# A change to a kernel

A Trainium2 kernel in raw Bass. Each change is traced through the code before it is run; then its result is given, and at the end why.

## The inputs

From the reference program:

~~~python
D_MODEL = 2048
BATCH = 1
SEQ = 256
DEPTH = 1
GLA_HEADS = 4
GLA_DK = 128
GLA_DV = 256
GLA_RANK = 16
GLA_GATE_TEMP = 16.0
GLA_CHUNK = 64
GLA_K = GLA_HEADS * GLA_DK
GLA_V = GLA_HEADS * GLA_DV
MOBA_HEADS = 8
MOBA_HD = 128
MOBA_W = MOBA_HEADS * MOBA_HD
MOBA_BLOCK = 256
MOBA_TOPK = 3
MOBA_QCHUNK = 32
IN_SIZES = (GLA_K, GLA_K, GLA_V, GLA_V, GLA_RANK, MOBA_W, MOBA_W, MOBA_W, D_MODEL, D_MODEL)
IN_WIDTH = sum(IN_SIZES)
FFN_DIM = 5632
CONV_WIDTH = 3
N_MOD = 6
EPS = 1e-6
kernel_name = "hybrid_gla_moba_convffn_block"
_drawn_inputs = setup_inputs
def setup_inputs(seed: int = 0) -> dict:
    key = jax.random.key(seed)
    ks = jax.random.split(key, 20)
    D, L = D_MODEL, DEPTH
    def w(k, shape, fan_in, s=1.0):
        return jax.random.normal(k, shape, jnp.float32) * (s * fan_in ** -0.5)
    def gain(k, shape):
        return 1.0 + 0.05 * jax.random.normal(k, shape, jnp.float32)
    return {
        "x": jax.random.normal(ks[0], (BATCH, SEQ, D), jnp.float32),
        "c": jax.random.normal(ks[1], (BATCH, D), jnp.float32),
        "w_ada": w(ks[2], (L, D, N_MOD * D), D, 0.5),
        "b_ada": 0.02 * jax.random.normal(ks[3], (L, N_MOD * D), jnp.float32),
        "g_pre_mix": gain(ks[4], (L, D)),
        "w_in": w(ks[5], (L, D, IN_WIDTH), D),
        "w_alpha_up": w(ks[6], (L, GLA_RANK, GLA_K), GLA_RANK),
        "b_alpha": 0.1 * jax.random.normal(ks[7], (L, GLA_K), jnp.float32),
        "g_gla_head": gain(ks[8], (L, GLA_DV)),
        "w_gla_out": w(ks[9], (L, GLA_V, D), GLA_V),
        "w_moba_out": w(ks[10], (L, MOBA_W, D), MOBA_W),
        "w_o": w(ks[11], (L, D, D), D),
        "g_post_mix": gain(ks[12], (L, D)),
        "g_pre_ffn": gain(ks[13], (L, D)),
        "w_up": w(ks[14], (L, D, 2 * FFN_DIM), D),
        "w_conv": w(ks[15], (L, CONV_WIDTH, 2 * FFN_DIM), CONV_WIDTH),
        "b_conv": 0.02 * jax.random.normal(ks[16], (L, 2 * FFN_DIM), jnp.float32),
        "w_down": w(ks[17], (L, FFN_DIM, D), FFN_DIM),
        "g_post_ffn": gain(ks[18], (L, D)),
    }
def setup_inputs(seed=0):
    import zlib
    import numpy as np
    out = dict(_drawn_inputs(seed))
    spreads = {}
    factors = {'b_alpha': 4.361,
     'g_gla_head': 4.412,
     'g_post_mix': 3.842,
     'g_pre_ffn': 2.85,
     'b_conv': 7.648,
     'g_post_ffn': 4.078}
    for name, (base, spread) in spreads.items():
        noise = np.random.default_rng([zlib.crc32(name.encode()), seed]).standard_normal(out[name].shape)
        drawn = base * np.exp(spread * noise) if base else spread * noise
        out[name] = __import__('jax').numpy.asarray(drawn.astype(out[name].dtype))
    for name, factor in factors.items():
        out[name] = (out[name] * factor).astype(out[name].dtype)
    return out
~~~

## The kernel

This version passes the check below. Parts that the changes do not touch are left out, as marked.

~~~python
import concourse.bass as bass
from concourse import mybir
from contextlib import ExitStack
F32 = mybir.dt.float32
F32R = mybir.dt.float32r
U8 = mybir.dt.uint8
ALU = mybir.AluOpType
ACT = mybir.ActivationFunctionType
AX = mybir.AxisListType
ds = bass.ds
P = 128
KB = 1024
def layer_kernel(nc, x, c, w_ada, b_ada, g_pre_mix, w_in, w_alpha_up, b_alpha, g_gla_head, w_gla_out,
                 w_moba_out, w_o, g_post_mix, g_pre_ffn, w_up, w_conv, b_conv, w_down, g_post_ffn, out):
    TOK, D = x.shape[1], x.shape[2]
    TT = TOK // P
    KT = D // P
    FFN = w_down.shape[1]
    FT = FFN // P
    RANK, GLA_K = w_alpha_up.shape[1], w_alpha_up.shape[2]
    DV = g_gla_head.shape[1]
    HEADS = GLA_K // P
    GLA_V = HEADS * DV
    MOBA_W = w_moba_out.shape[1]
    EPS = 1e-6
    SCALE = float(P) ** -0.5
    GATE_TEMP = 16.0
    CW = 2048
    C_GQ, C_GK, C_GV = 0, GLA_K, 2 * GLA_K
    C_GR = C_GV + GLA_V
    C_LOW = C_GR + GLA_V
    C_MQ = C_LOW + RANK
    C_MK, C_MV = C_MQ + MOBA_W, C_MQ + 2 * MOBA_W
    C_GA = C_MQ + 3 * MOBA_W
# ... lines 35 to 41 stand in the diff
    W_UP = W_WO + KT
    W_DOWN = W_UP + 4 * UP_ITERS
    GATE_CB = [list(range(8)), list(range(7, -1, -1))] * 2
    GATE_PAIR = [[0, 1, 2, 0, 1, 2, 0, 1], [1, 0, 2, 1, 0, 2, 1, 0]] * 2
    def gate_at(w):
        q, s = divmod(w if w < W_LOW else w - 1, 8)
        return q, s
    def gate_copied(q, s):
        return (q == 0 and s < 5) or (q == 1 and s < 3)
    def gate_stays(q, s):
        return q < 3 and s > 4
    def copies_through(q, s):
        return sum(gate_copied(a, b) for a in range(4) for b in range(8) if (a, b) <= (q, s))
    def adds_through(q, s):
        return sum(not gate_copied(a, b) and not gate_stays(a, b) for a in range(4) for b in range(8) if (a, b) <= (q, s))
    WIDE_FROM, WIDE_TO = 8, 68
    def unit_slot(u):
        return (2, 3, 0, 1)[u % 4] if WIDE_FROM <= u < WIDE_TO else u % 2
    def unit_fills(u):
        return sum(unit_slot(v) == unit_slot(u) for v in range(u + 1))
    def last_in_slot(u):
        return max((v for v in range(u) if unit_slot(v) == unit_slot(u)), default=-1)
    UNITS_3 = {25: 1, 26: 1, 27: 1, 28: 2, 29: 2, 30: 2, 31: 2, 32: 1}
    UNITS_H = [2, 1, 1, 1, 1, 1, 1, 2, 2, 2, 2, 2]
    UNITS_L = [2, 1, 1, 1, 1, 1, 1, 2, 2, 1, 0, 0]
    UNITS_M = [1] * 13 + [2] + [1] * 2
    assert sum(UNITS_3.values()) + (HEADS - 1) * sum(UNITS_H) + sum(UNITS_L) + sum(UNITS_M) == 6 * KT
    M_SH1, M_SC1, M_GT1, M_SH2, M_SC2, M_GT2 = range(6)
    PART_COL = [M_SH2 * D, M_SH2 * D + 1024, M_SC2 * D, M_SC2 * D + 1024, M_GT1 * D, M_GT1 * D + 1024, M_GT2 * D, M_GT2 * D + 1024]
    MERGE = [(0, 0, 0), (0, 1, 0), (1, 0, 0), (0, 0, 1), (1, 1, 0), (0, 1, 1), (1, 0, 1), (1, 1, 1),
# ... lines 72 to 83 left out
    with ctx:
        base = -(-nc.sbuf_base // 64) * 64
        def at(name, kb, shape, dt=F32):
            return nc.alloc_sbuf_tensor_at(name, [P] + shape, dt, offset=base + int(kb * KB))
        def sem(name):
            return ctx.enter_context(nc.semaphore(name))
        raw = at("raw", 0, [4, CW])
        lo = at("lo", 0, [4, CW], F32R)
        hi = at("hi", 32, [4, CW], F32R)
        hT = at("hT", 64, [KT, 2 * TOK], F32R)
        xT = at("xT", 64, [KT, 2 * TOK])
        og_om = at("og_om", 64, [16, 2 * TOK], F32R)
        yo = at("yo", 64, [TT, D])
        junk3 = at("junk3", 80, [4, 512])
        NCOL = 96 + 66 + 352
        cols = at("cols", 96, [NCOL])
        ident = at("ident", 98.25, [P])
        ones = at("ones", 98.75, [P])
        mods = at("mods", 99.25, [6, KT])
        ccol = at("ccol", 99.625, [KT])
        scol = at("scol", 99.6875, [KT])
        stat = at("stat", 99.75, [48])
        eps = at("eps", 99.9375, [1])
        modsf = mods[:, :, :].rearrange("p m k -> p (m k)")
        GA = at("GA", 100, [2, TT, D])
        junk = at("junk", 100, [D])
        yt = at("yt", 100, [TT, D])
        h32b = at("h32b", 116, [4, 4, P])
        junk2 = at("junk2", 124, [4, 512])
        diag = at("diag", 204.5, [TT, P])
        G2 = at("G2", 100, [D])
        cv = at("cv", 108, [2, TOK])
        ub = at("ub", 110, [2, TOK])
        up = at("up", 112, [2, TOK + 2])
        asp = at("asp", 116, [4, 2 * TOK], F32R)
        xn = at("xn", 132, [TT, D])
        zabs = at("zabs", 132, [TT, GLA_K])
        zmin = at("zmin", 136, [TT, GLA_K])
# ... lines 122 to 127 stand in the diff
        ada2 = at("ada2", 140, [2, 1024])
        ada = at("ada", 148, [2, 1024])
        maskf = at("maskf", 156, [8, P])
        acc_a = at("acc_a", 156, [1024])
        adar = at("adar", 160, [8, 1024])
        h32 = at("h32", 192, [4, TOK])
        rows = at("rows", 196, [6, P])
        walpha = at("walpha", 199, [GLA_K])
        tri = at("tri", 203, [P])
        bT = at("bT", 160, [HEADS, TOK])
        tri_back = at("tri_back", 146, [P])
        eb = at("eb", 165, [2, TOK])
        Mb = at("Mb", 168, [2, TOK])
        A = at("A", 170, [3, P])
        ot = at("ot", 171.5, [2, TOK])
        C = at("C", 173.5, [P])
        ssb = at("ssb", 175.5, [2, 2 * TOK])
        pT = at("pT", 179.5, [2, 3 * P])
        qk = at("qk", 182.5, [2, TOK])
        grt = at("grt", 184.5, [2, TOK])
        tg = at("tg", 186.5, [2, TOK])
        mqk = at("mqk", 188.5, [2, 2, TOK])
        vmv = at("vmv", 192.5, [TT, 512])
        tmp = at("tmp", 196.5, [2, 2, TOK])
        acc_b = at("acc_b", 200.5, [1024])
        causal = at("causal", 204.5, [2 * TOK])
        mask8 = at("mask8", 206.5, [8, P], U8)
        side8 = at("side8", 207.5, [2, P], U8)
        mT = at("mT", 160, [KT, 2 * TOK], F32R)
        G1 = at("G1", 192, [D])
        aT = at("aT", 160, [FT, TOK])
        ps = ctx.enter_context(nc.psum_tensor("ps", [P, 8, 512], F32))
        COL_PRE1, COL_PRE2, COL_GH, COL_CONV = 96, 128, 160, 162
        COL_CB = COL_CONV + 3 * 2 * FT
        def sems(names):
            return [sem(n) for n in names.split()]
        c_in, x_in, rows_in, gate_in, xr_in, bias_in, g1_in, g2_in = sems("c_in x_in rows_in gate_in xr_in bias_in g1_in g2_in")
        arr = sems("arr0 arr1 arr2 arr3")
        unit_in = sems("unit_in0 unit_in1 unit_in2 unit_in3 unit_in4 unit_in5 unit_in6 unit_in7")
        ada_in = sems("ada_in0 ada_in1 ada_in2 ada_in3")
        hi_done, lo_done, used = sems("hi_done lo_done used")
        pool_step, dve_step, act_step, conv_step = sems("pool_step dve_step act_step conv_step")
        unit_done, ada_used, acc_zero, mod_done, mods_ready, part_read = sems(
            "unit_done ada_used acc_zero mod_done mods_ready part_read")
# ... lines 172 to 176 left out
        low_x, low_ready, z_done, z_abs, z_ln, la_ready, tri_done, bT_ready = sems(
            "low_x low_ready z_done z_abs z_ln la_ready tri_done bT_ready")
# ... lines 179 to 225 left out
        def _(sp):
            def fill(w, dst, src):
                sp.dma_start(dst, src).then_inc(arr[w % 4], 16)
            def grid(w, n):
                return raw[:, w % 4, :].rearrange("p (k n) -> p k n", n=n)
# ... lines 231 to 234 left out
            def load_head(I, n):
                w = W_HEAD + HEAD_N * I + n
                if n < 2:
                    dst = raw[:, w % 4, :].rearrange("p (k two n) -> p k two n", two=2, n=P)
# ... lines 239 to 245 left out
            def load_row(w, src, kt):
                for j in range(2):
                    fill(w, raw[:, w % 4, 1024 * j:1024 * (j + 1)], src[:, kt, 1024 * j:1024 * (j + 1)])
# ... lines 249 to 257 left out
            for w in range(W_HEAD):
                if w >= 4:
                    sp.wait_ge(used, w - 3)
                if w == W_LOW:
# ... lines 262 to 293 left out
            with sp.Fori(0, FT // 4) as i:
                for n in range(4):
                    w = W_DOWN + n
                    sp.wait_ge(used, 4 * i + w - 3)
                    for j in range(2):
                        fill(w, raw[:, w % 4, 1024 * j:1024 * (j + 1)], wdn[:, ds(4 * i + n, 1), 1024 * j:1024 * (j + 1)])
# ... lines 300 to 307 left out
        def _(pool):
# ... lines 309 to 341 left out
            made(pool.memset(tri_back[:, :], 1.0 / GATE_TEMP))
            made(pool.affine_select(out=tri_back[:, :], in_=tri_back[:, :], compare_op=ALU.is_ge, fill=0.0, base=0,
                                    pattern=[[-1, P]], channel_multiplier=1))
            for u in range(8 * KT):
# ... lines 346 to 354 left out
                if u == 6 * KT + 2:
# ... lines 356 to 358 left out
                    pool.tensor_copy(hi[:, W_UP % 4, :], raw[:, W_UP % 4, :]).then_inc(hi_done, 1)
# ... lines 360 to 369 left out
        def _(act):
            steps = [0]
            def link(ins):
                steps[0] += 1
                ins.then_inc(act_step, 1)
                act.wait_ge(act_step, steps[0])
            def split_hi(w):
                act.wait_ge(arr[w % 4], fills(w))
                act.activation(hi[:, w % 4, :], raw[:, w % 4, :], ACT.Copy).then_inc(hi_done, 1)
# ... lines 379 to 389 left out
            act.dma_start(walpha[0:RANK, :], w_alpha_up[0]).then_inc(gate_in, 16)
            act.dma_start(walpha[RANK:RANK + 1, :], b_alpha).then_inc(gate_in, 16)
# ... lines 392 to 398 left out
            act.activation(cols[:, 0:426], ps[:, 0, 0:426], ACT.Copy).then_inc(cols_read, 1)
            act.activation(cols[:, 426:NCOL], ps[:, 1, 0:NCOL - 426], ACT.Copy).then_inc(cols_read, 1)
            act.wait_ge(cols_read, 1)
            act.activation(cols[:, COL_GH:COL_GH + 2], cols[:, COL_GH:COL_GH + 2], ACT.Copy, scale=0.5).then_inc(cols_read, 1)
            act.wait_ge(dve_step, 1)
            for tt in range(TT):
                act.activation(xn[:, tt, :], xn[:, tt, :], ACT.Copy, scale=stat[:, 2 + tt:3 + tt]).then_inc(xn_ready, 1)
            for b in range(8):
                act.wait_ge(xt_done, b + 1)
                two = ps[:, (b + 2) % 8, :].rearrange("p (k t) -> p k t", k=2)
                act.activation(xT[:, 2 * b:2 * b + 2, TOK:TOK + P], two[:, :, 0:P], ACT.Copy)
                act.activation(xT[:, 2 * b:2 * b + 2, TOK + P:], two[:, :, P:2 * P][:, :, ::-1], ACT.Copy).then_inc(xt_read, 1)
            def h_part(q):
                act.wait_ge(mods_ready, q + 1)
                act.wait_ge(h_ready, 2 * q)
                for j in range(2):
                    k = 4 * q + j
                    ins = act.activation(h32[:, j, :], xT[:, k, TOK:], ACT.Identity,
                                         bias=mods[:, M_SH1, k:k + 1], scale=mods[:, M_SC1, k:k + 1])
                ins.then_inc(h_act, 1)
                act.wait_ge(h_act, q)
                act.activation(hT[:, 4 * q:4 * q + 2, 0:TOK], h32[:, 0:2, :], ACT.Copy).then_inc(h_hi, 1)
                act.wait_ge(h_dve, q)
                act.activation(hT[:, 4 * q + 2:4 * q + 4, 0:TOK], h32[:, 2:4, :], ACT.Copy).then_inc(h_hi, 1)
            for w in range(3):
                split_hi(w)
            def gate_out(w):
                q, s = gate_at(w)
                if w != W_LOW and gate_copied(q, s):
                    cb, pair = GATE_CB[q][s], GATE_PAIR[q][s]
                    act.wait_ge(used, w + 1)
                    act.activation(GA[:, cb // 4, :, 512 * (cb % 4):512 * (cb % 4 + 1)], ps[:, 2 * pair:2 * pair + 2, :],
                                   ACT.Copy).then_inc(gate_copy, 1)
            for w in range(W_HEAD):
                if 0 < w < W_LOW:
                    gate_out(w - 1)
                if w < W_LOW and w % 8 == 6:
                    h_part(w // 8 + 1)
                split_hi(w + 3)
# ... lines 438 to 443 stand in the diff
                    act.wait_ge(z_abs, 1)
                    link(act.activation(zabs[:, :, :], zabs[:, :, :], ACT.Exp, scale=-1.0))
                    act.activation(zabs[:, :, :], zabs[:, :, :], ACT.Ln, bias=1.0).then_inc(z_ln, 1)
            def tail(prev, n):
                if n == 0:
                    for hd in range(2):
                        act.wait_ge(pt_done, 2 * prev + hd + 1)
                        act.activation(pT[:, hd, :], ps[:, 6 + hd, 0:3 * P], ACT.Copy).then_inc(ptc_done, 1)
                    act.wait_ge(evac, 5 * prev + 5)
                    act.activation(tg[:, :, :], grt[:, :, :], ACT.Tanh, scale=0.5).then_inc(tanh_done, 1)
                if n == 2:
                    t = om_tile(2 * prev)
                    act.wait_ge(pv_done, prev + 1)
                    if om_tile(2 * prev) >= 8:
                        act.wait_ge(ada_used, WIDE_TO)
                    act.activation(oo[:, t:t + 2, :], ps[:, 6:8, 0:TOK], ACT.Copy).then_inc(om_f, 1)
            def token_major(prev):
                act.wait_ge(rr_ready, prev + 1)
                for t in range(TT):
                    act.activation(ot[:, t, :], ps[:, 4, DV * t:DV * (t + 1)], ACT.Copy, scale=stat[:, 14 + t:15 + t]).then_inc(ot_done, 1)
            def branch_hi(chunk):
                cs = slice(4 * chunk, 4 * chunk + 4)
                act.activation(og_om[:, cs, 0:TOK], oo[:, cs, :], ACT.Copy).then_inc(oo_hi, 1)
            for I in range(HEADS):
                for n in range(HEAD_N):
                    w = W_HEAD + HEAD_N * I + n
                    if I and n == 0:
                        token_major(I - 1)
                    if I == HEADS - 1 and n == HEAD_N - 1:
# ... lines 473 to 477 left out
                    if n in (1, 3, 5, 9, 11):
# ... lines 479 to 481 left out
                        if g == 0:
                            if I:
                                act.wait_ge(evac, 5 * I - 1)
                            act.activation(tmp[:, 0, 0, :], ps[:, b, TOK:], ACT.Copy, scale=SCALE).then_inc(cross, 1)
                            act.activation(tmp[:, 0, 1, :], ps[:, b + 1, TOK:], ACT.Copy).then_inc(cross, 1)
                        elif g == 3:
                            act.activation(vmv[:, :, :], ps[:, b:b + 2, :], ACT.Copy).then_inc(vm_evac, 1)
                        else:
# ... lines 490 to 492 left out
                            act.activation(tmp[:, slot, :, :], ps[:, b:b + 2, TOK:], ACT.Copy).then_inc(cross, 1)
# ... lines 494 to 496 left out
                    if n == 3:
                        act.wait_ge(gram_done, 9 * I + 2)
                        act.activation(A[:, 1, :], ps[:, 5, 0:P], ACT.Copy).then_inc(a01_done, 1)
# ... lines 500 to 522 left out
            def merged_hi(cb):
# ... lines 524 to 526 left out
                act.activation(mT[:, 4 * cb:4 * cb + 4, 0:P], four[:, :, 0:P], ACT.Copy)
                act.activation(mT[:, 4 * cb:4 * cb + 4, P:TOK], four[:, :, P:TOK][:, :, ::-1], ACT.Copy).then_inc(mt_hi, 1)
# ... lines 529 to 566 left out
            def h2_round(b):
# ... lines 568 to 572 left out
                act.activation(hT[:, k0:k0 + 4, P * tt:P * (tt + 1)], h32b[:, slot, :, :], ACT.Copy).then_inc(h2_hi, 1)
# ... lines 574 to 609 left out
            def up_tasks(i, g, slots):
# ... lines 611 to 613 left out
                act.activation(cv[:, :, :], ps[:, 2 * g:2 * g + 2, TOK:], ACT.Copy).then_inc(cross5, 1)
# ... lines 615 to 622 left out
            def act_hi(kt, k):
                act.activation(asp[:, k, 0:TOK], aT[:, ds(kt, 1), :], ACT.Copy).then_inc(a_hi, 1)
            def up_pass(i, last=False, tasks=(1, 3)):
                for n in range(4):
# ... lines 627 to 633 left out
                    act.activation(hi[:, w % 4, :], raw[:, w % 4, :], ACT.Copy).then_inc(hi_done, 1)
            up_pass(0, tasks=(2, 3))
            with act.Fori(1, UP_ITERS - 1) as i:
                up_pass(i)
            up_pass(UP_ITERS - 1, True)
            def down_step(i, n, split):
                w = W_DOWN + n
                act.wait_ge(used, 4 * i + w + 1)
                act_hi(4 * i + n + 4, n)
                if split:
                    act.wait_ge(arr[(w + 3) % 4], 32 * i + fills(w + 3))
                    act.activation(hi[:, (w + 3) % 4, :], raw[:, (w + 3) % 4, :], ACT.Copy).then_inc(hi_done, 1)
            with act.Fori(0, FT // 4 - 1) as i:
                for n in range(4):
                    down_step(i, n, True)
            split_hi(W_DOWN + FT - 1)
            for tt in range(TT):
                for b in range(4):
                    y_square(1, tt, b)
                y_root(1, tt)
        @block.vector
        def _(dve):
            steps = [0]
            def link(ins, wait=True):
                ins.then_inc(dve_step, 1)
                steps[0] += 1
                if wait:
                    linked()
                return steps[0]
            def linked(k=None):
# ... lines 664 to 669 stand in the diff
                dve.wait_ge(unit_in[u % 8], 16 * (u // 8) + 16)
                a = acc0[:, q % 2, :, :].rearrange("p m n -> p (m n)")
                if t == 0:
                    ins = dve.tensor_scalar(a, adar[:, u % 8, :], scol[:, 0:1], None, ALU.mult)
                else:
                    dve.wait_ge(unit_done, u)
                    ins = dve.scalar_tensor_tensor(a, adar[:, u % 8, :], scol[:, t:t + 1], a, ALU.mult, ALU.add)
                ins.then_inc(unit_done, 1)
            ada_count = [0]
            def ada_unit():
                u = ada_count[0]
                ada_count[0] += 1
                part, t = divmod(u, KT)
                acc = acc_b if part in (1, 3, 5) else acc_a
                dve.wait_ge(ada_in[unit_slot(u)], 16 * unit_fills(u))
                if t == 0 and part < 4:
                    if part >= 2:
                        dve.wait_ge(mod_done, 4 + part - 1)
                    ins = dve.tensor_scalar(acc[:, :], unit_buffer(u), scol[:, 0:1], None, ALU.mult)
                else:
                    if t == 0:
                        dve.wait_ge(bias_in, 16 * (part - 3))
                    dve.wait_ge(ada_used, u)
                    ins = dve.scalar_tensor_tensor(acc[:, :], unit_buffer(u), scol[:, t:t + 1], acc[:, :], ALU.mult, ALU.add)
                ins.then_inc(ada_used, 1)
            def zero_acc(part):
                dve.memset((acc_b if part == 5 else acc_a)[:, :], 0.0).then_inc(acc_zero, 1)
            def shift_and_scale(q):
                qs = slice(4 * q, 4 * q + 4)
                dve.wait_ge(mod_done, q + 1)
                link(dve.tensor_tensor(mods[:, M_SH1:M_SC1 + 1, qs], ps[:, 6, 8 * q:8 * q + 8].rearrange("p (m k) -> p m k", m=2),
                                       cols[:, 0:2 * KT].rearrange("p (m k) -> p m k", m=2)[:, :, qs], ALU.add))
                dve.scalar_tensor_tensor(mods[:, M_SC1, qs], mods[:, M_SC1, qs], 1.0, cols[:, COL_PRE1 + 4 * q:COL_PRE1 + 4 * q + 4],
                                         ALU.add, ALU.mult).then_inc(mods_ready, 1)
                dve.wait_ge(mods_ready, q + 1)
            def h_scale(q):
                for j in range(2, 4):
                    k = 4 * q + j
                    ins = dve.tensor_scalar(h32[:, j, :], xT[:, k, TOK:], mods[:, M_SC1, k:k + 1], mods[:, M_SH1, k:k + 1], ALU.mult, ALU.add)
                ins.then_inc(h_dve, 1)
            def h_lo(q):
                for j in range(2):
                    ks = slice(4 * q + 2 * j, 4 * q + 2 * j + 2)
                    dve.wait_ge(h_hi, 2 * q + j - 1)
                    dve.tensor_tensor(hT[:, ks, TOK:], h32[:, 2 * j:2 * j + 2, :], hT[:, ks, 0:TOK].bitcast(F32), ALU.subtract).then_inc(h_ready, 1)
# ... lines 715 to 719 left out
            link(dve.reciprocal(stat[:, 2:4], stat[:, 2:4]))
# ... lines 721 to 724 left out
            def first_h(j):
                for k in (2 * j, 2 * j + 1):
                    ins = dve.tensor_scalar(h32[:, k, :], xT[:, k, TOK:], mods[:, M_SC1, k:k + 1], mods[:, M_SH1, k:k + 1], ALU.mult, ALU.add)
                link(ins)
                ks = slice(2 * j, 2 * j + 2)
                link(dve.tensor_copy(hT[:, ks, 0:TOK], h32[:, ks, :]))
                dve.tensor_tensor(hT[:, ks, TOK:], h32[:, ks, :], hT[:, ks, 0:TOK].bitcast(F32), ALU.subtract).then_inc(h_ready, 1)
# ... lines 732 to 741 left out
            def spread(t, offset, step, p, last=1):
                half = 2 ** (p - 1)
                return bass.AP(tensor=t.tensor, offset=t.offset + offset, ap=[list(t.ap[0]), [step, 2], [2 * half, P // (2 * half)], [last, half]])
            def level_decay(I, p):
                v, e = bT[:, I, :], eb[:, p % 2, :]
                if p >= 2:
                    dve.wait_ge(level_ready, 8 * I + p - 1)
                if p == 0:
                    dve.tensor_tensor(e[:, 0:P], v[:, P - 1:P].to_broadcast([P, P]), v[:, 0:P], ALU.subtract)
                    last = dve.tensor_copy(e[:, P:2 * P], v[:, P:2 * P])
                else:
                    half = 2 ** (p - 1)
                    dve.tensor_tensor(spread(e, 0, half, p), spread(v, half - 1, P + 1, p, 0), spread(v, 0, P + half, p), ALU.subtract)
                    last = dve.tensor_tensor(spread(e, P, half, p), spread(v, P, half - P, p), spread(v, P + half, -P - 1, p, 0), ALU.subtract)
                last.then_inc(e_ready, 1)
            def first_decays(I):
                level_decay(I, 0)
                level_decay(I, 1)
            def gate_out(w):
                q, s = gate_at(w)
                if w != W_LOW and not gate_copied(q, s) and not gate_stays(q, s):
                    cb, pair = GATE_CB[q][s], GATE_PAIR[q][s]
                    g = GA[:, cb // 4, :, 512 * (cb % 4):512 * (cb % 4 + 1)]
                    dve.wait_ge(used, w + 1)
                    dve.wait_ge(gate_copy, copies_through(min(q, 1), 7))
                    dve.tensor_tensor(g, g, ps[:, 2 * pair:2 * pair + 2, :], ALU.add).then_inc(gate_add, 1)
            LAST_UNITS = (4, 12, 20)
            for w in range(W_HEAD):
                q, s = gate_at(w)
                if w > W_LOW:
# ... lines 772 to 779 stand in the diff
                    shift_and_scale(q + 1)
                    h_scale(q + 1)
                    h_lo(q + 1)
                for _k in range(4 if w in LAST_UNITS else 0 if w - 1 in LAST_UNITS else 2):
                    if next_unit < 4 * KT:
                        head_unit(next_unit)
                        next_unit += 1
                if w in LAST_UNITS:
                    gate_out(w)
                split_lo(w + 3)
                if w == W_LOW:
                    dve.wait_ge(pool_step, 24)
                    dve.tensor_copy(mask8[:, 0, :], maskf[:, 0, :])
                    dve.tensor_tensor(mask8[:, 1:8, :], maskf[:, 1:8, :], maskf[:, 0:7, :], ALU.subtract)
                    link(dve.tensor_scalar(side8[:, :, :], causal[:, :].rearrange("p (t k) -> p t k", t=TT)[:, :, 0:P], 0.0, None, ALU.is_lt))
                if w == W_LOW + 3:
                    dve.wait_ge(z_abs, 1)
                    link(dve.tensor_scalar(zmin[:, :, :], ps[:, 6:8, :], 0.0, None, ALU.min))
                    dve.wait_ge(z_ln, 1)
                    dve.tensor_tensor(loga[:, :, :], zmin[:, :, :], zabs[:, :, :], ALU.subtract).then_inc(la_ready, 1)
                if w == W_LOW + 7:
                    dve.wait_ge(tri_done, 1)
                    dve.tensor_copy(bT[:, :, :].rearrange("p h t -> p (h t)"), ps[:, 6:8, :].rearrange("p b n -> p (b n)")).then_inc(bT_ready, 1)
                    dve.wait_ge(bT_ready, 1)
                    dve.memset(C[:, :], 0.0).then_inc(a_done, 1)
                    first_decays(0)
                for k in range(UNITS_3.get(w, 0)):
                    ada_unit()
            def level_operands(I, p):
                e, m = eb[:, p % 2, :], Mb[:, p % 2, :]
# ... lines 810 to 835 left out
            def evacuate(I, g, dst):
# ... lines 837 to 839 left out
                dve.tensor_tensor(dst, ps[:, b:b + 2, 0:TOK], tmp[:, slot, :, :], ALU.add).then_inc(evac, 1)
            def tail(prev, n):
                if n == 1:
                    dve.wait_ge(tanh_done, prev + 1)
                    link(dve.scalar_tensor_tensor(tg[:, :, :], tg[:, :, :], 1.0, grt[:, :, :], ALU.add, ALU.mult), wait=False)
# ... lines 845 to 851 left out
            def branch_lo(chunk):
                cs = slice(4 * chunk, 4 * chunk + 4)
                dve.wait_ge(oo_hi, chunk + 1)
                dve.tensor_tensor(og_om[:, cs, TOK:], oo[:, cs, :], og_om[:, cs, 0:TOK].bitcast(F32), ALU.subtract).then_inc(oo_ready, 1)
            for I in range(HEADS):
                for n in range(HEAD_N):
# ... lines 858 to 860 left out
                    if n == 1:
                        b = 2 * group_pair(I, 0)
                        dve.wait_ge(cross, 5 * I + 1)
                        dve.scalar_tensor_tensor(qk[:, 0, :], ps[:, b, 0:TOK], SCALE, tmp[:, 0, 0, :],
                                                 ALU.mult, ALU.add).then_inc(evac, 1)
                        dve.wait_ge(cross, 5 * I + 2)
                        dve.tensor_tensor(qk[:, 1, :], ps[:, b + 1, 0:TOK], tmp[:, 0, 1, :], ALU.add).then_inc(evac, 1)
# ... lines 868 to 870 left out
                    if n == 9:
                        for hd in range(2):
                            dve.wait_ge(qk_done, 2 * I + hd + 1)
                            link(dve.tensor_tensor(ssb[:, hd, 0:3 * P], ps[:, 6 + hd, 0:3 * P], causal[:, 0:3 * P], ALU.add))
                            for qt in range(TT):
                                link(dve.reduce_max(stat[:, 16 + 2 * hd + qt:17 + 2 * hd + qt], ssb[:, hd, score_cols(qt)], AX.X),
                                     wait=hd == 1 and qt == 1)
                        dve.tensor_scalar(stat[:, 20:24], stat[:, 16:20], -SCALE, None, ALU.mult).then_inc(nb_ready, 1)
                    if n == 2:
                        a_zero = link(dve.memset(A[:, 0:3:2, :], 0.0), wait=False)
                    if 3 <= n <= 10:
# ... lines 882 to 886 left out
                        if n == 10:
                            dve.wait_ge(p_ready, 4 * I + 4)
                            link(dve.reciprocal(stat[:, 28:32], stat[:, 24:28]), wait=False)
# ... lines 890 to 921 left out
            def merged(cb):
# ... lines 923 to 928 left out
                dve.tensor_tensor(GA[:, 0, :, cs], GA[:, 0, :, cs], GA[:, 1, :, cs], ALU.add).then_inc(m_done, 1)
            def merged_lo(cb):
# ... lines 931 to 933 left out
                dve.tensor_tensor(mT[:, 4 * cb:4 * cb + 4, TOK:TOK + P], four[:, :, 0:P],
                                  mT[:, 4 * cb:4 * cb + 4, 0:P].bitcast(F32), ALU.subtract)
                dve.tensor_tensor(mT[:, 4 * cb:4 * cb + 4, TOK + P:], four[:, :, P:TOK][:, :, ::-1],
                                  mT[:, 4 * cb:4 * cb + 4, P:TOK].bitcast(F32), ALU.subtract).then_inc(mt_ready, 1)
# ... lines 938 to 958 left out
            for kt in range(KT - 3):
# ... lines 960 to 967 left out
                if kt == 4:
                    link(dve.tensor_tensor(mods[:, M_SH2:M_GT2, :], mods[:, M_SH2:M_GT2, :],
                                           cols[:, M_SH2 * KT:5 * KT].rearrange("p (m k) -> p m k", m=2), ALU.add))
                    dve.scalar_tensor_tensor(mods[:, M_SC2, :], mods[:, M_SC2, :], 1.0, cols[:, COL_PRE2:COL_PRE2 + KT],
                                             ALU.add, ALU.mult).then_inc(mods_ready, 1)
# ... lines 973 to 975 left out
            def y_factor(branch, tt):
                dve.wait_ge(ysqrt, TT * branch + tt + 1)
                link(dve.reciprocal(stat[:, 4 + tt:5 + tt], stat[:, 4 + tt:5 + tt]))
# ... lines 979 to 983 left out
            def mixed(dst, gated_y_, tt, cs):
                return dve.scalar_tensor_tensor(dst[:, tt, cs], gated_y_[:, tt, cs], stat[:, 4 + tt:5 + tt], x2[:, tt, cs],
                                                ALU.mult, ALU.add)
            def token_scale(tt):
                dve.wait_ge(xsqrt, tt + 2)
                link(dve.reciprocal(stat[:, 6 + tt:7 + tt], stat[:, 6 + tt:7 + tt]))
                dve.tensor_scalar(diag[:, tt, :], ident[:, :], stat[:, 6 + tt:7 + tt], None, ALU.mult).then_inc(diag_ready, 1)
            def h2_scale(b, js):
# ... lines 992 to 995 left out
                for j in js:
                    ins = dve.tensor_scalar(h32b[:, slot, j, :], ps[:, bank, P * j:P * (j + 1)], mods[:, M_SC2, k0 + j:k0 + j + 1],
                                            mods[:, M_SH2, k0 + j:k0 + j + 1], ALU.mult, ALU.add)
                if js[-1] == 3:
                    ins.then_inc(h2_dve, 1)
            def h2_lo(b):
                k0, tt, bank, slot = h2_place(b)
                dve.wait_ge(h2_hi, H2_HI.index(b) + 1)
                dve.tensor_tensor(hT[:, k0:k0 + 4, TOK + P * tt:TOK + P * (tt + 1)], h32b[:, slot, :, :],
                                  hT[:, k0:k0 + 4, P * tt:P * (tt + 1)].bitcast(F32), ALU.subtract).then_inc(h2_ready, 1)
# ... lines 1006 to 1042 left out
            link(dve.memset(up[:, :, 0:2], 0.0))
            linked()
            def act_lo(kt, k):
                dve.wait_ge(a_hi, kt + 1)
                dve.tensor_tensor(asp[:, k, TOK:], aT[:, ds(kt, 1), :], asp[:, k, 0:TOK].bitcast(F32), ALU.subtract).then_inc(a_ready, 1)
            def row_unit(part, first, i, s):
# ... lines 1049 to 1052 left out
                dve.scalar_tensor_tensor(acc_a[:, :], ada[:, s, :], scol[:, ds(2 * i + (s - 2 * first), 1)], acc_a[:, :],
                                         ALU.mult, ALU.add).then_inc(ada_used, 1)
            def up_pass(i, last=False, row=None, sums=None, tasks=(1, 3)):
                for n in range(4):
# ... lines 1057 to 1059 left out
                    if n in tasks:
# ... lines 1061 to 1063 left out
                        dve.tensor_tensor(up[:, :, 2:], ps[:, 2 * g:2 * g + 2, 0:TOK], cv[:, :, :], ALU.add).then_inc(up_ready, 1)
                        for ct in range(2):
                            f = 2 * i + FT * g + ct
                            dve.wait_ge(cb_done, 2 * q + ct + 1)
                            dve.scalar_tensor_tensor(cv[:, ct, :], up[:, ct, 1:TOK + 1], cols[:, ds(f + COL_CONV + 2 * FT, 1)],
                                                     cv[:, ct, :], ALU.mult, ALU.add).then_inc(conv_step, 1)
                        dve.wait_ge(conv_step, 4 * i + 2 * g + 2)
                        dst = cv if g else ub
                        for ct in range(2):
                            f = 2 * i + FT * g + ct
                            ins = dve.scalar_tensor_tensor(dst[:, ct, :], up[:, ct, 0:TOK], cols[:, ds(f + COL_CONV, 1)],
                                                           cv[:, ct, :], ALU.mult, ALU.add)
# ... lines 1076 to 1081 left out
                    dve.tensor_tensor(lo[:, k, :], raw[:, k, :], hi[:, k, :].bitcast(F32), ALU.subtract).then_inc(lo_done, 1)
# ... lines 1083 to 1098 left out
            with dve.Fori(0, FT // 4 - 1) as i:
                for n in range(4):
# ... lines 1101 to 1103 left out
                    dve.tensor_tensor(lo[:, k, :], raw[:, k, :], hi[:, k, :].bitcast(F32), ALU.subtract).then_inc(lo_done, 1)
# ... lines 1105 to 1120 left out
        def _(pe):
            def mm(out_, lhsT, rhs, start=True, stop=True):
                return pe.matmul(out_, lhsT, rhs, start=start, stop=stop)
            def weights_still(k, acts, k0, kn, bank, remainders, before=None):
                for j in range(8):
                    if before:
                        before(k0 + j)
                    for ct in range(2):
                        mm(ps[:, bank + ct, :], hi[:, k, 256 * j + P * ct:256 * j + P * (ct + 1)], acts[:, k0 + j, :], k0 + j == 0, False)
                pe.wait_ge(lo_done, remainders)
                for j in range(8):
                    for ct in range(2):
                        ins = mm(ps[:, bank + ct, TOK:], lo[:, k, 256 * j + P * ct:256 * j + P * (ct + 1)], acts[:, k0 + j, 0:TOK],
                                 False, k0 + j == kn - 1)
                return ins
            def tokens_still(k, acts, k0, bank, first, last, remainders, before=None):
                for j in range(4):
                    if before:
                        before(k0 + j)
                    for tt in range(TT):
                        w_hi = hi[:, k, 512 * j:512 * (j + 1)]
                        mm(ps[:, bank + tt, :], acts[:, k0 + j, P * tt:P * (tt + 1)], w_hi, first and j == 0, False)
                        mm(ps[:, bank + tt, :], acts[:, k0 + j, TOK + P * tt:TOK + P * (tt + 1)], w_hi, False, False)
                pe.wait_ge(lo_done, remainders)
                for j in range(4):
                    for tt in range(TT):
                        ins = mm(ps[:, bank + tt, :], acts[:, k0 + j, P * tt:P * (tt + 1)], lo[:, k, 512 * j:512 * (j + 1)], False, last and j == 3)
                return ins
            def one_row_tile(k, acts, first, last_, tt, remainders, blocks=range(4)):
                a_hi_, a_lo_ = acts[:, P * tt:P * (tt + 1)], acts[:, TOK + P * tt:TOK + P * (tt + 1)]
                for b in blocks:
                    mm(ps[:, 4 * tt + b, :], a_hi_, hi[:, k, 512 * b:512 * (b + 1)], first, False)
                    mm(ps[:, 4 * tt + b, :], a_lo_, hi[:, k, 512 * b:512 * (b + 1)], False, False)
                pe.wait_ge(lo_done, remainders)
                for b in blocks:
                    ins = mm(ps[:, 4 * tt + b, :], a_hi_, lo[:, k, 512 * b:512 * (b + 1)], False, last_)
                return ins
            def last_four(b, w0, acts, k0, freed):
                cs = slice(512 * b, 512 * (b + 1))
                for j in range(4):
                    k = (w0 + j) % 4
                    a_hi_, a_lo_ = acts[:, k0 + j, P:2 * P], acts[:, k0 + j, TOK + P:TOK + 2 * P]
                    mm(ps[:, 4 + b, :], a_hi_, hi[:, k, cs], False, False)
                    mm(ps[:, 4 + b, :], a_lo_, hi[:, k, cs], False, False)
                    ins = mm(ps[:, 4 + b, :], a_hi_, lo[:, k, cs], False, j == 3)
# ... lines 1166 to 1172 left out
            nc_ = 2 * FT
            for j in range(3):
                pe.transpose(ps[:, 0, COL_CONV + nc_ * j:COL_CONV + nc_ * (j + 1)], rows[0:nc_, 2 + j, :], ident[0:nc_, 0:nc_])
            pe.transpose(ps[:, 1, 0:nc_], rows[0:nc_, 5, :], ident[0:nc_, 0:nc_]).then_inc(colsT, 1)
            pe.wait_ge(xn_ready, TT)
            for b in range(8):
                if b == 6:
                    pe.wait_ge(cols_read, 2)
                for j in range(2):
                    for tt in range(TT):
                        k = 2 * b + j
                        ins = pe.transpose(ps[:, (b + 2) % 8, TOK * j + P * tt:TOK * j + P * (tt + 1)], xn[:, tt, P * k:P * (k + 1)], ident[:, :])
                ins.then_inc(xt_done, 1)
            def spare(n):
                for j in range(n):
                    mm(ps[:, 7, :], ident[:, :], xn[:, 0, 512 * j:512 * (j + 1)])
            def first_sums(q):
                pe.wait_ge(unit_done, KT * q + KT)
                for j in range(8):
                    ins = mm(ps[:, 6, 8 * q + j:8 * q + j + 1], acc0[:, q % 2, j // 4, P * (j % 4):P * (j % 4 + 1)], ones[:, 0:1])
                ins.then_inc(mod_done, 1)
            pe.wait_ge(xt_read, 6)
            spare(1)
            for u in (KT - 3, KT - 2, KT - 1):
                pe.wait_ge(unit_done, u)
                spare(1)
            first_sums(0)
            spare(2)
            for w in range(W_HEAD):
# ... lines 1202 to 1214 stand in the diff
                if s >= 3:
                    if gate_copied(q, s - 3):
                        pe.wait_ge(gate_copy, copies_through(q, s - 3))
                    else:
                        pe.wait_ge(gate_add, adds_through(q, s - 3))
                pe.wait_ge(hi_done, w + 1)
                def h_is_ready(k):
                    if k % 2 == 0:
                        pe.wait_ge(h_ready, k // 2 + 1)
                tokens_still(w % 4, hT, 4 * q, 2 * GATE_PAIR[q][s], fresh, q == 3 or not gate_stays(q, s), w + 1,
                             h_is_ready if s == 0 else None).then_inc(used, 1)
                if q < 3 and s == 6:
                    if q == 0:
                        pe.wait_ge(unit_done, 2 * KT - 1)
                        spare(1)
                    first_sums(q + 1)
                if w == W_LOW + 2:
                    pe.wait_ge(low_ready, 1)
                    pe.wait_ge(gate_in, 32)
                    for tt in range(TT):
                        ins = mm(ps[:, 6 + tt, :], galow[0:RANK + 1, P * tt:P * (tt + 1)], walpha[0:RANK + 1, :])
                    ins.then_inc(z_done, 1)
                if w == W_LOW + 6:
                    pe.wait_ge(la_ready, 1)
                    pe.wait_ge(pool_step, 26)
                    for h in range(HEADS):
                        for tt in range(TT):
                            col = TOK * (h % 2) + P * tt
                            ins = mm(ps[:, 6 + h // 2, col:col + P], loga[:, tt, P * h:P * (h + 1)], (tri_back if tt else tri)[:, :])
                    ins.then_inc(tri_done, 1)
            def gram(I, p):
                bank = 4 if p % 2 else 5
                pe.wait_ge(level_ready, 8 * I + p + 1)
                if p == 0:
                    if I:
                        pe.wait_ge(og_f, I)
                    mm(ps[:, 5, 0:P], Mb[:, 0, 0:P], Mb[:, 0, P:]).then_inc(gram_done, 1)
# ... lines 1252 to 1256 left out
                mm(ps[:, bank, 0:P], Mb[:, p % 2, 0:P], Mb[:, p % 2, P:]).then_inc(gram_done, 1)
            def causal_product(out_, values, weights):
                mm(out_, values[0], weights[:, 0:2 * P], True, False)
                return mm(out_[:, P:2 * P], values[1], weights[:, 2 * P:3 * P], False, True)
# ... lines 1261 to 1279 left out
            for I in range(HEADS):
                for n in range(HEAD_N):
# ... lines 1282 to 1293 left out
                    if g == 3:
                        tokens_still(w % 4, hT, 4 * (n - 6), b, n == 6, n == 9, w + 1).then_inc(used, 1)
                    else:
                        weights_still(w % 4, hT, 8 * (n % 2), KT, b, w + 1).then_inc(used, 1)
                    if I:
                        tail(I - 1, n)
                    if n == 3:
                        pe.wait_ge(evac, 5 * I + 2)
                        for t in range(TT):
                            ts = slice(P * t, P * (t + 1))
                            ins = mm(ps[:, 4, ts], qk[:, 1, ts], qk[:, 0, ts])
# ... lines 1305 to 1307 left out
                    if n == 5:
# ... lines 1309 to 1312 left out
                        for j in range(8):
                            ins = mm(ps[:, 6, j:j + 1], acc[:, P * j:P * (j + 1)], ones[:, 0:1])
                        ins.then_inc(mod_done, 1)
                    if n == 9:
                        pe.wait_ge(evac, 5 * I + 4)
                        pe.wait_ge(part_read, I + 1)
                        for hd in range(2):
                            for qt in range(TT):
                                ins = mm(ps[:, 6 + hd, score_cols(qt)], mqk[:, 0, hd, P * qt:P * (qt + 1)], mqk[:, 1, hd, 0:P * (qt + 1)])
                            ins.then_inc(qk_done, 1)
                    if n == 11:
                        pe.wait_ge(vm_evac, I + 1)
                        pe.wait_ge(a_done, I + 2)
                        mm(ps[:, 4, 0:DV], A[:, 0, :], vmv[:, 0, 0:DV])
                        mm(ps[:, 4, DV:2 * DV], A[:, 1, :], vmv[:, 0, 0:DV], True, False)
                        mm(ps[:, 4, DV:2 * DV], A[:, 2, :], vmv[:, 1, 0:DV], False, True).then_inc(av_done, 1)
# ... lines 1329 to 1360 left out
            def row_sums(acc, bank):
                for b in range(2):
                    ins = mm(ps[:, bank + b, :], ones[:, :], acc[:, 512 * b:512 * (b + 1)])
# ... lines 1364 to 1399 left out
            def scaled_T(b):
                k0, tt, bank, slot = h2_place(b)
                for j in range(4):
                    ins = mm(ps[:, bank, P * j:P * (j + 1)], x2[:, tt, P * (k0 + j):P * (k0 + j + 1)], diag[:, tt, :])
# ... lines 1404 to 1408 left out
            for j in range(12):
                mm(ps[:, h2_place(1)[2], :], mT[:, 0, 0:P], mT[:, 0, :])
# ... lines 1411 to 1417 left out
            def up_pass(i, sums=None, order=range(4)):
                for p_, n in enumerate(order):
# ... lines 1420 to 1423 left out
                    weights_still((W_UP + p_) % 4, hT, 8 * (n % 2), KT, 2 * g, 4 * i + W_UP + p_ + 1,
# ... lines 1425 to 1476 left out
~~~

## The check

Each version is built for the chip and then run in the instruction-level simulator with its race detector on. The run must end, and the outputs must be finite and agree with the reference within bounds. A version can fail by a data race, a semaphore race, a deadlock, NaN or inf, wrong values, a read of memory that it has not written, or a refusal by the build. The simulator fills memory that was never written with NaN and refuses most reads of bytes that still belong to an earlier tile.

## Change 1, to the kernel above

~~~diff
--- before.py
+++ after.py
@@ -35,7 +35,7 @@
     assert (TOK, D, TT, KT, DV, HEADS, GLA_V, MOBA_W) == (256, 2048, 2, 16, 256, 4, 1024, 1024)
     HEAD_N, MERGE_N = 12, 16
     UP_ITERS = FFN // 256
-    W_LOW = 24
+    W_LOW, LOW_AT = 24, 32
     W_HEAD = 33
     W_MERGE = W_HEAD + HEADS * HEAD_N
     W_WO = W_MERGE + MERGE_N
@@ -122,6 +122,7 @@
         loga = at("loga", 140, [TT, GLA_K])
         galow = at("galow", 144, [TOK])
         galow_x = at("galow_x", 145, [TOK])
+        galow_lo = at("galow_lo", 146, [TOK])
         oo = at("oo", 132, [16, TOK])
         x2 = at("x2", 132, [TT, D])
         acc0 = at("acc0", 148, [2, 2, 512])
@@ -438,6 +439,7 @@
                 if w == W_LOW:
                     act.wait_ge(used, w + 1)
                     act.activation(galow_x[0:RANK, :], ps[0:RANK, 7, TOK:], ACT.Copy).then_inc(low_x, 1)
+                    act.activation(galow_lo[0:RANK, :], ps[LOW_AT:LOW_AT + RANK, 7, 0:TOK], ACT.Copy).then_inc(low_x, 1)
                 if w == W_LOW + 2:
                     act.wait_ge(z_done, 1)
                     act.activation(zabs[:, :, :], ps[:, 6:8, :], ACT.Abs).then_inc(z_abs, 1)
@@ -664,6 +666,11 @@
                 dve.wait_ge(dve_step, steps[0] if k is None else k)
             def split_lo(w):
                 dve.wait_ge(hi_done, w + 1)
+                if w == W_LOW:
+                    low_hi, low_raw = (t[:, w % 4, :].rearrange("p (k n) -> p k n", n=P) for t in (hi, raw))
+                    dve.tensor_tensor(low_hi[:, :, LOW_AT:LOW_AT + RANK], low_raw[:, :, 0:RANK],
+                                      low_hi[:, :, 0:RANK].bitcast(F32), ALU.subtract).then_inc(lo_done, 1)
+                    return
                 dve.tensor_tensor(lo[:, w % 4, :], raw[:, w % 4, :], hi[:, w % 4, :].bitcast(F32), ALU.subtract).then_inc(lo_done, 1)
             def head_unit(u):
                 q, t = divmod(u, KT)
@@ -772,8 +779,9 @@
                     gate_out(w)
                 if w == W_LOW:
                     link(dve.memset(galow[0:32, :], 1.0))
-                    dve.wait_ge(low_x, 1)
-                    dve.tensor_tensor(galow[0:RANK, :], ps[0:RANK, 7, 0:TOK], galow_x[0:RANK, :], ALU.add).then_inc(low_ready, 1)
+                    dve.wait_ge(low_x, 2)
+                    link(dve.tensor_tensor(galow[0:RANK, :], ps[0:RANK, 7, 0:TOK], galow_x[0:RANK, :], ALU.add))
+                    dve.tensor_tensor(galow[0:RANK, :], galow[0:RANK, :], galow_lo[0:RANK, :], ALU.add).then_inc(low_ready, 1)
                 if 0 < w < W_LOW and w - 1 not in LAST_UNITS:
                     gate_out(w - 1)
                 if q < 3 and s == 6:
@@ -1202,13 +1210,11 @@
                 q, s = gate_at(w)
                 if w == W_LOW:
                     pe.wait_ge(hi_done, w + 1)
+                    pe.wait_ge(lo_done, w + 1)
                     for k in range(KT):
                         if k >= 12 and k % 2 == 0:
                             pe.wait_ge(h_ready, k // 2 + 1)
-                        mm(ps[:, 7, :], hi[:, w % 4, P * k:P * (k + 1)], hT[:, k, :], k == 0, False)
-                    pe.wait_ge(lo_done, w + 1)
-                    for k in range(KT):
-                        ins = mm(ps[:, 7, TOK:], lo[:, w % 4, P * k:P * (k + 1)], hT[:, k, 0:TOK], False, k == KT - 1)
+                        ins = mm(ps[:, 7, :], hi[:, w % 4, P * k:P * (k + 1)], hT[:, k, :], k == 0, k == KT - 1)
                     ins.then_inc(used, 1)
                     continue
                 fresh = q == 0 or s >= 3
~~~

### Trace

1. The hunks in order.
- Constants: `LOW_AT = 32` joins `W_LOW = 24`.
- Allocation: `galow_lo = at("galow_lo", 146, [TOK])` is added.
- ACT at w = 24: a second copy reads `ps[32:48, 7, 0:TOK]` and writes `galow_lo[0:16]`; `low_x` rises to 2.
- `split_lo(24)`: writes columns 32:48 of each 128-column group of `hi` slot 0, leaves `lo` alone, and increments `lo_done` once.
- DVE at w = 24: waits for `low_x` 2, then does two adds into `galow`, linked by `dve_step`.
- PE at w = 24: one loop of 16 matmuls into bank 7, after waits on `hi_done` and `lo_done` at 25; the second loop goes.

2. Arithmetic of the packed weights. Slot 24 % 4 = 0, 2048 columns, 16 groups of 128. The old first loop used `hi[:, w % 4, P * k:P * (k + 1)]` and took output rows 0:16, so each group's columns 0:16 hold the low-rank weights. The new view with `n=P` has the same grouping. Columns 32:48 become raw minus hi. Output rows 0:16 hold w_hi·h_hi in columns 0:256 and w_hi·h_lo in 256:512; rows 32:48 hold w_lo·h_hi in columns 0:256. The three terms summed into `galow` are the three old terms. The arithmetic closes.

3. Does `split_lo(24)` race on `hi` or `raw`? ACT fills `hi` slot 0 and increments `hi_done`; DVE waits for `hi_done` 25. The input columns 0:16 and the output columns 32:48 are disjoint. PE waits for `lo_done` 25 before its first matmul and only then raises `used` to 25. The fill for w = 28 waits `used >= 25`, and ACT's `split_hi(28)` waits for that fill. Both reuses come after the DVE access. `lo_done` still rises by one per w (24 to 25). No fault there.

4. Can the earlier `lo_done` wait deadlock? DVE calls `split_lo(24)` in its trip w = 21 and needs `hi_done` 25, which ACT gives in its own trip 21. Neither depends on PE's item 24. The `h_ready` 7 and 8 needed at k = 12 and 14 come from DVE trip 22, after PE's sums in trip 22. No cycle.

5. Accumulation flags in bank 7. k = 0 starts and k = 15 stops over all 512 columns. Rows outside 0:16 and 32:48 are not read. ACT's read starts at partition 32, a quadrant start, with 16 partitions, and writes SBUF from partition 0; ACT may read PSUM. ACT and DVE do not meet in bank 7, since DVE's read waits for `low_x` 2. Later writes of bank 7 by PE (the z product at w = 26) wait for `low_ready`, which follows that read.

6. The DVE chain. The first add is linked, so `dve_step` is waited on before the second add reads `galow`. The Trainium skill's Vector engine page says a same-engine read-after-write is not made safe by the DRAIN; this link supplies the wait. `steps` is raised by `link` itself, so later absolute waits that go through it follow. `low_ready` is still raised once. Closed.

7. Who else owns the bytes of `galow_lo`? Offset 146 KiB, 256 fp32 = 1024 B per partition: 146.0 to 147.0. Neighbours: `galow` 144 to 145, `galow_x` 145 to 146, `loga` 140 to 144. But `tri_back = at("tri_back", 146, [P])` occupies 146.0 to 146.5 on all partitions. The first 128 columns of `galow_lo[0:16]` are exactly the rows 0 to 15 of `tri_back`.

8. Are the lifetimes disjoint? Pool writes `tri_back` by `made(pool.memset(tri_back[:, :], 1.0 / GATE_TEMP))` and the `affine_select` after it. PE reads it at w = 30 in `(tri_back if tt else tri)`, after `pe.wait_ge(pool_step, 26)`. ACT writes `galow_lo` at w = 24, following only `used >= 25`. DVE reads `galow_lo` in its trip 24, before it reaches `dve.wait_ge(pool_step, 24)`. The printed waits order neither access against Pool's writes, and no Pool wait for `low_x` or `low_ready` is printed. Pool's preceding lines are left out. PE's wait for 26 at w = 30 is the printed wait that covers the finished table, and it comes six items after the ACT write. ACT's `used` wait inherits only what PE had waited for by item 24.

9. What follows under each order? If Pool finishes before ACT, rows 0 to 15 of `tri_back` hold tiny w_lo·h_hi products in place of the 1/16 triangle. The second token tile's cumulative decay then loses or distorts its first 16 tokens' terms. If Pool comes later, it may overwrite `galow_lo` before DVE reads it, adding 1/16 or 0 to `galow`. Neither order leaves both buffers intact, unless Pool's writes fall between DVE's read and PE's item 30, which no printed line enforces.

10. The other overlaps at 146. `xn` (132 to 148) has its second row last read by the transposes, long before item 24. `ada2` (140 to 148) is used from unit 8 on, and already shares bytes with `loga` and `tri_back`, whose reads run to w = 30; a guard for those covers an earlier last read of `galow_lo`.

11. Weighing. The packing and semaphore counts hold. The shared bytes between `galow_lo` and `tri_back` are a write-write conflict of ACT and Pool (and a read by DVE against Pool) that no printed wait orders, which the race detector is expected to report first. Were a left-out line to order Pool before ACT, PE would still read a `tri_back` that ACT had partly overwritten. The forecast is a data race.

Verdict before the run: it fails with a data race (chance of passing: 4 in 100).

### Result

The version failed with a data race.

~~~text
RaceCondition: Single-core race (core 0)
WRITE(galow_lo_82) without proper synchronization with prior op WRITE(tri_back_96) which is Pool instruction #31, but this WRITE is only synchronized with Pool instructions through #9.
Prior Instruction I-791 :  PL TensorScalarAffineSelect wait:S[pool_step]>=25 out=[dt.float32@tri_back_96_set:[[128, 128], [1, 128]]] in=[R[Pool_zero], dt.float32@tri_back_96_set:[[128, 128], [1, 128]]] base=0 pattern=[[-1, 128]] channel_multiplier=1 compare_op=AluOpType.is_ge fill_value=nan  update:S[pool_step]++1
Current Instruction I-1217 : ACT Activation out=[dt.float32@galow_lo_82_set:[[256, 16], [1, 256]]] in=[dt.float32@ps_set+134656:[[4096, 16], [1, 256]], 0, 1, 0] func=ActivationFunctionType.Copy  update:S[low_x]++1
~~~

## Trying a fix

Steps 7 and 8 found it: the current write I-1217 is ACT's copy into `galow_lo`, the prior write I-791 is Pool's `affine_select` on `tri_back`, both at 146. ACT is synchronized with Pool only through #9, not #31. Disjoint bytes are needed; 146.5 to 148 holds no contemporary.

~~~diff
--- before.py
+++ after.py
@@ -123,5 +123,5 @@
         galow = at("galow", 144, [TOK])
         galow_x = at("galow_x", 145, [TOK])
-        galow_lo = at("galow_lo", 146, [TOK])
+        galow_lo = at("galow_lo", 146.5, [TOK])
         oo = at("oo", 132, [16, TOK])
         x2 = at("x2", 132, [TT, D])
~~~

`tri_back` ends at 146.5 and `acc0` starts at 148, so 146.5 to 147.5 is clear of both. `xn`, `ada2`, `oo` and `x2` still cover these bytes, as they cover `galow`; `low_ready` follows the last read of `galow_lo`, so a guard for `galow` after the z product covers it. The remaining risks are a left-out guard and a left-out literal count on `dve_step`, which gains one; both look small. Chance of passing: 88 in 100.

The patched version passed the check.

The pass confirms that disjoint bytes end the race; the patched version was not run on a chip. The patch cures the fault: it moves one buffer, adds no wait and keeps the whole change. The extra `dve_step` count named as a risk comes from the change, not from the move. That the left-out guards cover later users of these bytes is borne out only in the simulator. The sentence "Disjoint bytes are needed" is too strict: by the printed lines, a Pool wait for `low_ready` before its memset of `tri_back` would also keep the two uses apart. That was not run, and the Pool lines around it are left out.

## Why change 1 failed

Two buffers that are each needed whole from first write to last use, and whose uses may meet in time, need disjoint bytes, or a wait or an explicit drain that puts the first write of the one after the last use of the other. That `galow_lo` and `tri_back` shared 146 to 146.5 comes from the code's offsets; the Trainium skill's architecture page calls unsynced concurrent access to the same memory a real hazard. Before the change, `galow_x` ended at 146, where `tri_back` begins. A chip is exposed too (not run): the copy could overwrite a finished table, or a late Pool write spoil `galow_lo`.

The trace in hindsight. The forecast of the failing version was right; steps 7 and 8 decided it.

Step 9 is false in "its first 16 tokens' terms": the second tile is stored reversed through `two[:, :, P:2 * P][:, :, ::-1]`, so rows 0 to 15 are tokens 255 down to 240, its last 16.

Step 8 rested on left-out Pool lines; the message settles that doubt, and with it step 11's case of a hidden order. Step 10 leaves out `oo` and `x2`, which also cover these bytes; the try names them. Its guard for `ada2` is also in left-out lines; the patched version shows no fault there in the simulator. The trace named no second fault, and the run of the patched version showed none.

To carry over. When a change adds a buffer at a fixed offset, compute its start and end and compare them with every `at` line of the file, including those far from the hunk. For each overlap whose use may coincide in time, find the wait that puts the later buffer's first write after the earlier buffer's last use. A wait that only orders the two writers is not enough: with Pool's write ordered before ACT's, the table would still be overwritten before PE reads it.
